# A change to a kernel

A Trainium2 kernel in Tile. Each change is traced through the code before it is run; then its result is given, and at the end why.

## The inputs

From the reference program:

~~~python
D_MODEL = 2048
BATCH = 1
SEQ = 256
DEPTH = 1
CHUNK = 64
Q_BLOCK = 128
RET_HEADS = D_MODEL // 256
RET_DK = 128
RET_DV = 128
RET_QK = RET_HEADS * RET_DK
RET_WIDTH = RET_HEADS * RET_DV
MLA_HEADS = D_MODEL // 256
MLA_NOPE = 128
MLA_ROPE = 64
MLA_DV = 128
MLA_Q_RANK = 768
MLA_KV_RANK = 512
MLA_WIDTH = MLA_HEADS * MLA_DV
MIX_WIDTH = RET_WIDTH + MLA_WIDTH
IN_SIZES = (RET_QK, RET_QK, RET_WIDTH, RET_WIDTH, MLA_Q_RANK, MLA_KV_RANK, MLA_ROPE)
IN_WIDTH = RET_QK * 2 + RET_WIDTH * 2 + MLA_Q_RANK + MLA_KV_RANK + MLA_ROPE
D_FF = 4 * D_MODEL
ROPE_BASE = 10000.0
EPS = 1e-5
DEEPNORM_ALPHA = (2.0 * DEPTH) ** 0.25
DEEPNORM_BETA = (8.0 * DEPTH) ** -0.25
kernel_name = 'hymba_retention_mla_deepnorm_block'
_drawn_inputs = setup_inputs
def setup_inputs(seed: int = 0) -> dict:
    key = jax.random.key(seed)
    ks = jax.random.split(key, 16)
    f32 = jnp.float32
    x = jax.random.normal(ks[0], (BATCH, SEQ, D_MODEL), f32)
    offset = jax.random.randint(ks[1], (BATCH, 1), 0, 1024, dtype=jnp.int32)
    positions = offset + jnp.arange(SEQ, dtype=jnp.int32)[None, :]
    col_scale = jnp.concatenate([
        jnp.ones((2 * RET_QK,), f32),
        jnp.full((RET_WIDTH,), DEEPNORM_BETA, f32),
        jnp.ones((IN_WIDTH - 2 * RET_QK - RET_WIDTH,), f32)])
    w_in = jax.random.normal(ks[2], (DEPTH, D_MODEL, IN_WIDTH), f32) * (D_MODEL ** -0.5) * col_scale
    q_norm_g = 1.0 + 0.02 * jax.random.normal(ks[3], (DEPTH, MLA_Q_RANK), f32)
    w_uq = jax.random.normal(ks[4], (DEPTH, MLA_Q_RANK, MLA_HEADS * (MLA_NOPE + MLA_ROPE)), f32) * (MLA_Q_RANK ** -0.5)
    kv_norm_g = 1.0 + 0.02 * jax.random.normal(ks[5], (DEPTH, MLA_KV_RANK), f32)
    w_uk = jax.random.normal(ks[6], (DEPTH, MLA_KV_RANK, MLA_HEADS * MLA_NOPE), f32) * (MLA_KV_RANK ** -0.5)
    w_uv = jax.random.normal(ks[7], (DEPTH, MLA_KV_RANK, MLA_HEADS * MLA_DV), f32) * (MLA_KV_RANK ** -0.5) * DEEPNORM_BETA
    ret_gn_g = 1.0 + 0.02 * jax.random.normal(ks[8], (DEPTH, RET_WIDTH), f32)
    w_out = jax.random.normal(ks[9], (DEPTH, MIX_WIDTH, D_MODEL), f32) * (MIX_WIDTH ** -0.5) * DEEPNORM_BETA
    ln1_g = 1.0 + 0.02 * jax.random.normal(ks[10], (DEPTH, D_MODEL), f32)
    ln1_b = 0.02 * jax.random.normal(ks[11], (DEPTH, D_MODEL), f32)
    w_up = jax.random.normal(ks[12], (DEPTH, D_MODEL, D_FF), f32) * (D_MODEL ** -0.5) * DEEPNORM_BETA
    w_down = jax.random.normal(ks[13], (DEPTH, D_FF, D_MODEL), f32) * (D_FF ** -0.5) * DEEPNORM_BETA
    ln2_g = 1.0 + 0.02 * jax.random.normal(ks[14], (DEPTH, D_MODEL), f32)
    ln2_b = 0.02 * jax.random.normal(ks[15], (DEPTH, D_MODEL), f32)
    return {'x': x, 'positions': positions, 'w_in': w_in, 'q_norm_g': q_norm_g, 'w_uq': w_uq,
            'kv_norm_g': kv_norm_g, 'w_uk': w_uk, 'w_uv': w_uv, 'ret_gn_g': ret_gn_g,
            'w_out': w_out, 'ln1_g': ln1_g, 'ln1_b': ln1_b, 'w_up': w_up, 'w_down': w_down,
            'ln2_g': ln2_g, 'ln2_b': ln2_b}
def setup_inputs(seed=0):
    import zlib
    import numpy as np
    out = dict(_drawn_inputs(seed))
    spreads = {}
    factors = {'q_norm_g': 8.0,
     'kv_norm_g': 8.0,
     'ret_gn_g': 34.695,
     'ln1_g': 7.81,
     'ln1_b': 7.878,
     'ln2_g': 7.739,
     'ln2_b': 7.648}
    for name, (base, spread) in spreads.items():
        noise = np.random.default_rng([zlib.crc32(name.encode()), seed]).standard_normal(out[name].shape)
        drawn = base * np.exp(spread * noise) if base else spread * noise
        out[name] = __import__('jax').numpy.asarray(drawn.astype(out[name].dtype))
    for name, factor in factors.items():
        out[name] = (out[name] * factor).astype(out[name].dtype)
    return out
~~~

## The kernel

This version passes the check below. Parts that the changes do not touch are left out, as marked.

~~~python
from contextlib import ExitStack
import numpy as np
import concourse.bass as bass
import concourse.tile as tile
from concourse import mybir
from concourse._compat import with_exitstack
F32 = mybir.dt.float32
F32R = mybir.dt.float32r
I32 = mybir.dt.int32
AF = mybir.ActivationFunctionType
ALU = mybir.AluOpType
P = 128
D = 2048
S = 256
KT = D // P
CHUNK = 64
H = 8
# ... lines 18 to 31 left out
ORDER = (tuple(range(16)), (14, 15, 11, 12, 13) + tuple(range(11)))
SEVEN = ((4, 7, 9, 12, 14, 17, 19, 22, 25, 27), (2, 4, 7, 9, 12, 14, 17, 19, 22))
STORED = (12, 9, 22, 25, 4, 7)
SEVEN_PARTS = ('s0', 's1', 'w0', 's2', 'w2', 's3', 'w1', 'w3')
X1_AT = ((1, 2), 16)
UP_STEP = 1
FIRST_SUMS = (3, 5, 6)
LATE_AT = 5
# ... lines 40 to 47 stand in the diff
UP_SEVEN = ((), (3, 5)) + 6 * (UP_PAIRS,)
NHELD = 4
STAGE_AT = 24
NSLOT = 5
X_AFTER = {0: (1, 1), 1: (2, 2), 3: (4, 4), 6: (8, 4), 10: (12, 4)}
class Cols:
    def __init__(self, pieces, width):
# ... lines 55 to 59 left out
class Job:
    def __init__(self, load, pieces, slotted):
# ... lines 62 to 64 left out
        self.slots = None
        self.left = None
        self.seven = False
        self.held = False
# ... lines 69 to 74 left out
def kernel_body(
# ... lines 76 to 81 left out
    w_ret: bass.AP,
# ... lines 83 to 85 left out
    w_out: bass.AP,
    w_up: bass.AP,
    w_down: bass.AP,
    gains: bass.AP,
    ln_rows: bass.AP,
    dec: bass.AP,
    small: bass.AP,
# ... lines 93 to 98 stand in the diff
    slab = ctx.enter_context(tc.tile_pool(name="slab", bufs=3))
    mid = ctx.enter_context(tc.tile_pool(name="mid", bufs=1))
    wraw = ctx.enter_context(tc.tile_pool(name="wraw", bufs=NRAW))
    wsp = ctx.enter_context(tc.tile_pool(name="wsp", bufs=NSLOT))
    work_cm = tc.tile_pool(name="work", bufs=1)
    work = work_cm.__enter__()
    psum = ctx.enter_context(tc.tile_pool(name="psum", bufs=4, space=bass.MemoryType.PSUM))
    def acc(name):
# ... lines 107 to 115 stand in the diff
            job = jobs[state["dma"]]
            if job.raw_user and sum(j.raw_user for j in jobs[:state["dma"] + 1]) > raws:
                break
            job.load()
            state["dma"] += 1
    def left(job):
        if job.left is None:
            job.left = list(range(len(job.pieces)))
            if job.slots is None:
                job.slots = [i if job.slotted else None for i in job.left]
        return job.left
    def next_piece(force):
        while state["job"] < len(jobs) and not left(jobs[state["job"]]):
            state["job"] += 1
        if state["job"] == len(jobs):
            return False
        job = jobs[state["job"]]
        if job.held:
            return False
        load_ahead(state["job"])
        i = job.left[0]
        if job.slots[i] is not None and not force and len(holders) >= NSLOT and not holders[-NSLOT][0]:
            loose = [p for p in job.left if job.slots[p] is None]
# ... lines 139 to 142 left out
        if job.slots[i] is not None:
            holders.append(job.free[job.slots[i]])
        job.pieces[i]()
        return True
    def use(job, n=None):
        while any(n is None or i < n for i in left(job)):
            next_piece(True)
        return Cols(job.hi, job.width), Cols(job.lo, job.width)
    def use_slot(job, w):
        while any(job.slots[i] == w for i in left(job)):
            next_piece(True)
    def free(job, pieces=None):
        for i, f in enumerate(job.free):
            if pieces is None or i in pieces:
                f[0] = True
    def raw_tile(job, name):
        job.raw = wraw.tile([P, 2048], F32, tag="raw", name=name)
        return job.raw
    def weights(src, n, name, into=None, width=1024, cuts=None):
        job = Job(None, [], into is None)
        job.width = width
        spans = list(zip(cuts, cuts[1:])) if cuts else [(0, n)]
        def load():
            raw = raw_tile(job, f"raw_{name}")
            for i, (a, b) in enumerate(spans):
                (nc.scalar if name == "mla0" and i == 0 else nc.sync).dma_start(raw[:, a:b], src[:, a:b])
        def piece(i):
            a, m = i * width, min(width, n - i * width)
            if into is None:
                hi = wsp.tile([P, 1024], F32R, tag="hi", name=f"hi_{name}_{i}")
                lo = wsp.tile([P, 1024], F32R, tag="lo", name=f"lo_{name}_{i}")
            else:
                hi, lo = into(i)
            job.hi.append(hi)
            job.lo.append(lo)
# ... lines 178 to 183 left out
        job.load = load
        job.pieces = [lambda i=i: piece(i) for i in range((n + width - 1) // width)]
        job.free = [[False] for _ in job.pieces]
        jobs.append(job)
        return job
    def other(load, pieces):
        job = Job(None, pieces, False)
        job.load = lambda: load(job)
        job.free = []
        jobs.append(job)
        return job
    side = []
    def unit(pieces=2):
        state["unit"] += 1
        for g in list(side):
            if next(g, "end") == "end":
                side.remove(g)
        for _ in range(pieces):
            if not next_piece(False):
                break
    xhl = slab.tile([P, KT, 512], F32R, tag="slab", name="xhl")
    ml = slab.tile([P, 8192], F32, tag="slab", name="ml")
    xraw = ml[:, 0:KT * S]
    mix = slab.tile([P, KT, 512], F32R, tag="slab", name="mix")
    def x_job(k0, n):
        def load(job):
            nc.sync.dma_start(xraw[:, k0 * S:(k0 + n) * S], x_t[:, k0 * S:(k0 + n) * S])
        def piece():
            v = xraw[:, k0 * S:(k0 + n) * S].rearrange("p (k t) -> p k t", k=n)
            nc.vector.tensor_copy(xhl[:, k0:k0 + n, 0:S], v)
            nc.vector.tensor_sub(xhl[:, k0:k0 + n, S:], v, xhl[:, k0:k0 + n, 0:S].bitcast(F32))
# ... lines 215 to 226 left out
    def constants():
# ... lines 228 to 234 left out
        ang = work.tile([P, 2, 96], F32, tag="q2", name="ang", bufs=2)
        kk = work.tile([P, 2, 96], F32, tag="t2", name="kk")
        for tb in range(2):
# ... lines 238 to 251 left out
    def rsqrt_eps(dst, src, n):
        t = stat.tile([P, 4], F32, tag="rs", name="rs")
        nc.vector.tensor_scalar(t[:, :n], src, EPS, None, op0=ALU.add)
        nc.gpsimd.tensor_tensor(dst, t[:, :n], mhalf[:, :n], op=ALU.pow)
    def rot(dst1, dst2, raw, cs, sn, n, w):
# ... lines 257 to 259 left out
        t = work.tile([P, 512], F32, tag="t2", name="t2")
# ... lines 261 to 265 left out
    def xstat(accs, steps, widths, first, last, tb, banks=None):
        for i, (hl, kt, hi, lo, off) in enumerate(steps):
            h = hl[:, kt, tb * P:(tb + 1) * P]
            l = hl[:, kt, S + tb * P:S + (tb + 1) * P]
            for x_part, w_part, fst, lst in ((h, hi, True, False), (h, lo, False, False), (l, hi, False, True)):
                a = off
                for j, w in enumerate(widths):
                    if banks is None or j in banks:
                        nc.tensor.matmul(accs[j][:, :w], x_part, w_part[:, a:a + w],
                                         start=first and fst and i == 0,
                                         stop=last and lst and i == len(steps) - 1)
                    a += w
    extra = {}
# ... lines 279 to 285 left out
    def weights_pair(name, load, half, columns, sums=None, seven=False, into=None):
        job = Job(None, [], into is None or None in into)
        def shaped(t, like):
            return t if len(like.shape) == 2 else t.rearrange("p (f c) -> p f c", c=P)
        def split(i, src, n=1024):
            if into is None or into[i] is None:
                hi = wsp.tile([P, 1024], F32R, tag="hi", name=f"hi_{name}_{i}")
                lo = wsp.tile([P, 1024], F32R, tag="lo", name=f"lo_{name}_{i}")
            else:
                o = into[i] * 2048
                hi, lo = extra["sx"][:, o:o + 1024], extra["sx"][:, o + 1024:o + 2048]
# ... lines 297 to 304 left out
        def first():
            a, b, t13 = columns(job, extra["t13"])
# ... lines 307 to 309 left out
        def second():
            b12, b22 = half(job, 0, 4, 8), half(job, 1, 4, 8)
            nc.vector.tensor_sub(b12, b22, shaped(extra["t13"][:, 0:512], b22))
        def third():
            b21 = half(job, 1, 0, 4)
            nc.vector.tensor_sub(shaped(extra["t4"], b21), b21, half(job, 0, 4, 8))
        job.load = lambda: load(job)
        job.seven = seven
        if not seven:
            job.pieces = [lambda e=e: split(e, half(job, e, 0, 8)) for e in range(2)]
            job.slots = [e if into is None or into[e] is None else None for e in range(2)]
        else:
            parts = {"s0": token_part, "s1": first, "s2": second, "s3": third,
                     "w0": lambda: split(0, half(job, 1, 0, 8)), "w1": lambda: split(1, half(job, 0, 0, 8)),
                     "w2": lambda: split(2, extra["t13"]), "w3": lambda: split(3, extra["t4"], 512)}
            job.pieces = [parts[p] for p in SEVEN_PARTS]
            job.slots = [int(p[1]) if p[0] == "w" else None for p in SEVEN_PARTS]
        job.hi, job.lo = [None] * 4, [None] * 4
        job.free = [[False] for _ in range(4 if seven else 2)]
        jobs.append(job)
# ... lines 330 to 332 left out
    def seven_products(job, x, k, sums, cb, mb, first, last, done=None):
        for a, w, o, pb, alone in ((("x", 1, 0), 0, 0, cb[0][0], False), (("s", 3), 0, 512, cb[0][1], False),
                                   (("s", 0), 2, 0, mb[2], True), (("s", 2), 2, 512, mb[3], True),
                                   (("x", 0, 0), 1, 0, mb[0], True), (("s", 1), 1, 512, mb[1], True),
                                   (("x", 1, 1), 3, 0, cb[1][0], False)):
            use_slot(job, w)
            if a[0] == "x":
                h, l = (x[:, k + a[1], i * S + a[2] * P:i * S + (a[2] + 1) * P] for i in range(2))
            else:
                h, l = (sums[:, a[1], i] for i in range(2))
            hi, lo = job.hi[w][:, o:o + 512], job.lo[w][:, o:o + 512]
            for x_part, w_part, fst, lst in ((h, hi, True, False), (h, lo, False, False), (l, hi, False, True)):
                nc.tensor.matmul(pb, x_part, w_part, start=alone and first and fst, stop=alone and last and lst)
            if o or w == 3:
                free(job, (w,))
                if done and w == 1:
                    side.append(done)
                unit()
    x_job(0, 1)
    j_mla, j_ret, j_out = [], [], []
    for k in range(KT):
        j_mla.append(weights(w_mla[k], NMLA, f"mla{k}", cuts=(0, 512, 1024, NMLA) if k < 2 else None))
        if k in X_AFTER:
            x_job(*X_AFTER[k])
    def half_pair(name, src, seven):
        def load(job):
            nc.sync.dma_start(raw_tile(job, f"raw_{name}"), src)
        def half(job, e, i, j):
            return job.raw[:, e * 1024 + i * P:e * 1024 + j * P]
        def columns(job, t):
            return (job.raw.rearrange("p (e j c) -> p e j c", e=2, j=2)[:, :, 1],
# ... lines 364 to 378 stand in the diff
            nc.vector.tensor_add(st[:, 0], r0[:, P:], r1[:, P:])
            nc.vector.tensor_sub(st[:, 2], r0[:, 0:P], r0[:, P:])
            nc.vector.tensor_sub(st[:, 1], st[:, 0], r0[:, 0:P])
            nc.vector.tensor_sub(st[:, 3], r1[:, 0:P], st[:, 1])
            yield
            nc.scalar.copy(v[:, :, 0], st)
# ... lines 385 to 389 left out
    j_qk = [weights(w_qk[h], 1280, f"qk{h}") for h in range(H)]
# ... lines 391 to 393 left out
    def staged_out(i):
        def into(j):
            if i == 0:
                t = work.tile([P, 2048], F32R, tag="big", name=f"wsx{j}", bufs=2)
                return t[:, 0:1024], t[:, 1024:2048]
            if "out" not in staged:
                staged["out"] = slab.tile([P, 8192], F32R, tag="slab", name="wst")
            o = (2 * i - 2 + j) * 2048
            return staged["out"][:, o:o + 1024], staged["out"][:, o + 1024:o + 2048]
        return into
# ... lines 404 to 410 stand in the diff
        j_out.append(row)
    norm_rows = {}
    def row_job(i):
        def load(job):
            norm_rows[i] = raw_tile(job, f"row{i}")
            nc.sync.dma_start(norm_rows[i], ln_rows[i:i + 1].partition_broadcast(P))
        other(load, [])
    def x1_job(half):
        a = half * 1024
        rows = []
        def load(job):
            rows.append(raw_tile(job, f"x1row{half}"))
# ... lines 423 to 425 left out
        def piece(i, tb):
            c = xt[:, tb, a:a + 1024]
# ... lines 428 to 430 left out
    def up_pair(b, kp):
        def load(job):
            raw = raw_tile(job, f"raw_wu{b}_{kp}")
            nc.sync.dma_start(raw.rearrange("p (f c) -> p f c", f=8),
                              w_up[8 * b:8 * b + 8, :, kp * 256:(kp + 1) * 256].rearrange("f p c -> p f c"))
        def half(job, e, i, j):
# ... lines 437 to 441 left out
        return weights_pair(f"wu{b}_{kp}", load, half, columns, None, kp in UP_SEVEN[b])
    def down_pair(p, pair, into=None, seven=None):
        def load(job):
            raw = raw_tile(job, f"raw_wd{p}_{pair}")
            nc.sync.dma_start(raw.rearrange("p (e c) -> p e c", e=2),
                              w_down[2 * pair:2 * pair + 2, :, p * 1024:(p + 1) * 1024].rearrange("e p c -> p e c"))
        def half(job, e, i, j):
            return job.raw[:, e * 1024 + i * P:e * 1024 + j * P]
        def sums():
            k = 2 * pair
            r0, r1 = (rr[k // 32][:, k % 32 + e] for e in range(2))
            st = spare_flat[:, seven * 512:(seven + 1) * 512].rearrange("p (i c) -> p i c", i=4)
            return token_sums(r0, r1, st, sums_of(seven, pair))
# ... lines 455 to 457 left out
        return weights_pair(f"wd{p}_{pair}", load, half, columns, None if seven is None or p == 1 and pair in STORED else sums, seven is not None, into)
    def sums_of(q, pair):
        q = 2 + STORED.index(pair) if pair in STORED else q
        return sums_view(extra["sx"][:, q * 1024:(q + 1) * 1024])
# ... lines 462 to 464 left out
    for b in range(1, 8):
        j_block.append([])
        for kp in range(8):
            j_block[b].append(up_pair(b, kp))
            if (b, kp) == X1_AT[0]:
# ... lines 470 to 472 left out
    for p in range(2):
        for n, pair in enumerate(pairs[p]):
            if p == 1 and n == X1_AT[1]:
                x1_job(1)
            if p == 0 or n < 32 - NHELD:
                j_down[p][pair] = down_pair(p, pair, None, SEVEN[p].index(n) % 2 if n in SEVEN[p] else None)
# ... lines 479 to 483 left out
    j_down[0][pairs[0][SEVEN[0][0]]].held = True
# ... lines 485 to 487 left out
    am = [[acc("m0"), acc("m1"), bank("m2")], [acc("m3"), acc("m4"), bank("m5")]]
# ... lines 489 to 491 left out
    qnT = ml[:, 0:2048].rearrange("p (h t) -> p h t", h=H)
    knT = ml[:, 2048:4096].rearrange("p (h t) -> p h t", h=H)
# ... lines 494 to 499 left out
    for kt in range(KT):
        hi, lo = use(j_mla[kt])
        last = kt == KT - 1
        if kt < 2:
            for fst, lst, w_part, halves in ((True, False, hi, (0, S)), (False, True, lo, (0,))):
                for j, w in enumerate(MW):
                    for tb in range(2):
                        for o in halves:
                            nc.tensor.matmul(am[tb][j][:, :w], xhl[:, kt, o + tb * P:o + (tb + 1) * P],
                                             w_part[:, j * 512:j * 512 + w],
                                             start=kt == 0 and fst and o == 0, stop=False)
        if kt >= 2:
            order = [(some, tb) for some in (((0, 1), (2,)) if kt % 2 == 0 else ((2,), (0, 1))) for tb in range(2)]
            for some, tb in sorted(order, key=lambda o: o[1]) if last else order:
                xstat(am[tb], [(xhl, kt, hi, lo, 0)], MW, False, last, tb, banks=some)
        for tb in range(2):
            if last:
                cp = nc.scalar.copy if tb == 0 else nc.vector.tensor_copy
                for b, w in enumerate(MW):
                    cp(lat[:, tb, b * 512:b * 512 + w], am[tb][b][:, :w])
        free(j_mla[kt])
        if kt == 5:
            side.append(constants())
        if kt == RET_SUMS_AT:
            side.append(ret_token_sums())
        unit(3)
    lhl = mid.tile([P, 10, 512], F32R, tag="mid", name="lhl")
    def latent_norm():
        mvs = []
        for tb in range(2):
# ... lines 530 to 538 left out
            mvs.append(mv)
            yield
        rss = []
        for tb in range(2):
# ... lines 543 to 546 left out
            rs = stat.tile([P, 2], F32, tag="rstd2", name="rstd2")
            rsqrt_eps(rs, ms, 2)
            rss.append(rs)
        yield
        for tb in range(2):
# ... lines 552 to 554 left out
        pk = bank("pk")
# ... lines 556 to 560 left out
        for kp in range(5):
            pt = bank(f"lt{kp}")
            for j in range(2):
                for tb in range(2):
                    nc.tensor.transpose(pt[:, j * S + tb * P: j * S + (tb + 1) * P],
                                        lat[:, tb, (2 * kp + j) * P:(2 * kp + j + 1) * P], ident)
            for j in range(2):
                k = 2 * kp + j
                g = gn[:, GQ + k:GQ + k + 1]
                nc.scalar.activation(lhl[:, k, 0:S], pt[:, j * S:(j + 1) * S], AF.Copy, scale=g)
                nc.vector.scalar_tensor_tensor(lhl[:, k, S:], pt[:, j * S:(j + 1) * S], g,
# ... lines 572 to 603 stand in the diff
        nc.vector.tensor_add(raws[1], raws[0], p6)
        nc.vector.tensor_add(vg[:, 0], raws[1], p5)
        yield
        nc.vector.tensor_add(raws[1], raws[1], p7)
# ... lines 608 to 629 stand in the diff
        def turn(tb):
# ... lines 631 to 651 stand in the diff
            for i in range(2):
                for tb in range(2):
                    nc.tensor.transpose(pt[:, i * S + tb * P:i * S + (tb + 1) * P],
                                        qk[tb][:, 2 * i + j].rearrange("p a w -> p (a w)"), ident)
            t = work.tile([P, 512], F32, tag="q2", name="qkT", bufs=2)
            nc.scalar.copy(t, pt)
            qkT.append(t)
        def scores(j):
            t = qkT[j]
            ps = bank(f"ps{c}{j}")
            nc.tensor.matmul(ps[:, 0:256], t[:, 256:384], t[:, 0:256], start=True, stop=True)
            nc.tensor.matmul(ps[:, 256:384], t[:, 384:512], t[:, 128:256], start=True, stop=True)
            sT = work.tile([P, 384], F32, tag="at", name="sT", bufs=2)
            nc.vector.tensor_mul(sT[:, 0:256], ps[:, 0:256], dc[:, j])
            nc.vector.tensor_mul(sT[:, 256:384], ps[:, 256:384], dc[:, j, 0:128])
            sTs.append(sT)
        def values(j, po):
            sT = sTs[j]
            o0 = po[:, j * P:(j + 1) * P]
            o1 = po[:, S + j * P:S + (j + 1) * P]
            v0 = vg[:, 0, j * P:(j + 1) * P]
            v1 = vg[:, 1, j * P:(j + 1) * P]
            nc.tensor.matmul(o0, sT[:, 0:128], v0, start=True, stop=True)
            nc.tensor.matmul(o1, sT[:, 128:256], v0, start=True, stop=False)
            nc.tensor.matmul(o1, sT[:, 256:384], v1, start=False, stop=True)
        transposes(0)
        yield
        transposes(1)
        scores(0)
        yield
        scores(1)
        po = bank(f"po{c}")
        values(0, po)
        yield
        values(1, po)
        st = stat.tile([P, 5, 6], F32, tag="st", name="st")
        mv = stat.tile([P, 4, 2], F32, tag="mv4", name="mv4")
        for g in range(4):
            nc.vector.bn_stats(st[:, g], po[:, g * P:(g + 1) * P])
        for g in range(4):
            nc.vector.bn_aggr(mv[:, g], st[:, g])
        rs = stat.tile([P, 4], F32, tag="rstd4", name="rstd4")
        rsqrt_eps(rs, mv[:, :, 1], 4)
        yield
        on = work.tile([P, 2, 256], F32, tag="t2", name="on")
        for g in range(4):
            tb, j = divmod(g, 2)
            nc.vector.tensor_scalar(on[:, tb, j * P:(j + 1) * P], po[:, g * P:(g + 1) * P],
                                    mv[:, g, 0:1], rs[:, g:g + 1], op0=ALU.subtract, op1=ALU.mult)
        nc.vector.tensor_mul(on, on, sg)
        yield
        yield
        pt = bank(f"pm{c}")
        for j in range(2):
            for tb in range(2):
                nc.tensor.transpose(pt[:, j * S + tb * P:j * S + (tb + 1) * P],
                                    on[:, tb, j * P:(j + 1) * P], ident)
        for j in range(2):
            k = 2 * c + j
            g = gn[:, GRET + k:GRET + k + 1]
            nc.scalar.activation(mix[:, k, 0:S], pt[:, j * S:(j + 1) * S], AF.Copy, scale=g)
            nc.vector.scalar_tensor_tensor(mix[:, k, S:], pt[:, j * S:(j + 1) * S], g,
                                           mix[:, k, 0:S].bitcast(F32), op0=ALU.mult, op1=ALU.subtract)
    ret_proj(0, ret_attn)
    def q_rope(pq):
        raw = knT.rearrange("p h t -> p (h t)")[:, 0:1024].rearrange("p (b c) -> p b c", b=2)
        rqo = knT.rearrange("p h t -> p (h t)")[:, 1024:2048].rearrange("p (b h a w) -> p b h a w", b=2, h=8, a=2)
        for tb in range(2):
            nc.scalar.copy(raw[:, tb], pq[tb][0])
        for tb in range(2):
# ... lines 722 to 724 left out
        for gp in range(2):
            pt = bank(f"pqt{gp}")
            for j in range(2):
                for tb in range(2):
                    g = 2 * gp + j
                    nc.tensor.transpose(pt[:, j * S + tb * P:j * S + (tb + 1) * P],
                                        rqo[:, tb, 2 * g:2 * g + 2].rearrange("p a b w -> p (a b w)"), ident)
            nc.scalar.copy(qrT[:, 2 * gp:2 * gp + 2], pt.rearrange("p (g t) -> p g t", g=2))
            yield
    pq = [[bank("pq0")], [bank("pq1")]]
    for g in range(2):
        hi, lo = use(j_qr[g])
        for tb in range(2):
            xstat(pq[tb], [(lhl, 3 * g + j, hi, lo, j * 512) for j in range(3)], (512,), g == 0, g == 1, tb)
        free(j_qr[g])
        if g == 1:
            side.append(q_rope(pq))
        unit()
    pv = [[acc(f"pv{tb}{j}") for j in range(2)] for tb in range(2)]
    for g in range(2):
        hi, lo = use(j_uv[g])
        for tb in range(2):
            xstat(pv[tb], [(lhl, 6 + 2 * g + j, hi, lo, j * 1024) for j in range(2)], (512, 512),
# ... lines 748 to 753 left out
            unit()
    def wstat_hi(pb, hl, k0, ks, hi, off, first, last=False):
        for i in ks:
            a = off + i * P
            nc.tensor.matmul(pb, hi[:, a:a + P], hl[:, k0 + i], start=first and i == ks[0],
# ... lines 759 to 764 left out
    extra["t13"] = work.tile([P, 1024], F32, tag="t13", name="rt13")
    for h in range(H):
        hi, lo = use(j_qk[h])
        if h == RET_FREE_AT:
            extra["t4"] = work.tile([P, 512], F32, tag="qk", name="rt4", bufs=2)
            j_ret[1][RET_SEVEN[1][0]].held = False
        parts = [(dst, k0, n, off, bank(f"pu{h}_{k0}")) for dst, k0, n, off in ((qnT, 0, 6, 0), (knT, 6, 4, 768))]
        for dst, k0, n, off, pb in parts:
            wstat_hi(pb, lhl, k0, range(n), hi, off, True)
        for dst, k0, n, off, pb in parts:
            wstat_lo(pb, lhl, k0, range(n), lo, off, True)
            nc.scalar.copy(dst[:, h], pb[:, S:])
# ... lines 777 to 785 stand in the diff
            q = slice(tb * P, (tb + 1) * P)
            nc.tensor.matmul(ps[:, lo_:hi_], qnT[:, h, q], knT[:, h, 0:n], start=True, stop=False)
            nc.tensor.matmul(ps[:, lo_:hi_], qrT[:, h // 2, q], kr[:, 0:n], start=False, stop=True)
        sm = att[:, h % 2]
        diag = ps.rearrange("p (b c) -> p b c", c=P)[:, 0:3:2]
        nc.vector.tensor_add(diag, diag, mask.unsqueeze(1).broadcast_to([P, 2, P]))
        mx = stat.tile([P, 2], F32, tag="mx", name="mx")
        nc.vector.reduce_max(mx[:, 0:1], ps[:, 0:128], axis=mybir.AxisListType.X)
        nc.vector.reduce_max(mx[:, 1:2], ps[:, 128:384], axis=mybir.AxisListType.X)
# ... lines 795 to 797 left out
        nc.scalar.activation(sm[:, 0:128], ps[:, 0:128], AF.Exp, bias=mx[:, 0:1], scale=SCALE,
                             accum_out=sums[:, 0:1])
        nc.scalar.activation(sm[:, 128:384], ps[:, 128:384], AF.Exp, bias=mx[:, 1:2], scale=SCALE,
                             accum_out=sums[:, 1:2])
        nc.vector.reciprocal(sums, sums)
        nc.vector.tensor_scalar(sm[:, 0:128], sm[:, 0:128], sums[:, 0:1], None, op0=ALU.mult)
# ... lines 804 to 830 stand in the diff
        if scaled:
            nc.vector.tensor_add(c, c, pb)
        else:
# ... lines 834 to 849 stand in the diff
                if half == 0 and i == KT // 2 - 1:
                    for j in range(2):
                        residual(tb, j, ao[tb][j], st1[tb])
                if tb == 1:
                    free(j_out[half][i])
                unit()
# ... lines 856 to 862 left out
    for i in range(3):
        w_staged += out_steps(1, KT // 2 - 3 + i)
    x1hl = slab.tile([P, KT, 512], F32R, tag="slab", name="x1hl")
    pts = {}
    xf = work.tile([P, 2, 4, P], F32, tag="xf", name="xf")
# ... lines 868 to 871 left out
    def n_norm(tb, ks):
        c = xt[:, tb, ks[0] * P:(ks[-1] + 1) * P]
        nc.vector.tensor_scalar(c, c, mvs[tb][:, 0:1], rss[tb], op0=ALU.subtract, op1=ALU.mult)
    def n_trans(tb, ks):
        pt = bank(f"x1t{tb}{ks[0]}")
        for i, k in enumerate(ks):
            pts[tb, k] = pt[:, i * P:(i + 1) * P]
            nc.tensor.transpose(pts[tb, k], xt[:, tb, k * P:(k + 1) * P], ident)
# ... lines 880 to 893 left out
    first_pb = [acc(f"up{ft}") for ft in range(NSPLIT)]
    def up_half(tb, ks, fts=range(NSPLIT)):
        t = slice(tb * P, (tb + 1) * P)
        for ft in fts:
            if ft == len(first_pb):
                first_pb.append(acc(f"up{ft}"))
# ... lines 900 to 905 left out
    def up_lo(ks, fts=range(NSPLIT)):
        for ft in fts:
            hi, lo = use(j_up[ft], (ks[-1] + 8) // 8)
            for k in ks:
                nc.tensor.matmul(first_pb[ft][:, 0:S], lo[:, k * P:(k + 1) * P], x1hl[:, k, 0:S],
                                 start=False, stop=k == KT - 1)
    def out_bank(tb, j, part=slice(0, 6), last=True):
        xstat(ao[tb], w_staged[part], (512, 512), False, last, tb, banks=(j,))
    out_bank(0, 0)
    residual(0, 2, ao[0][0], st1[0])
    unit()
    out_bank(0, 1)
    residual(0, 3, ao[0][1], st1[0])
    stats(0, st1[0])
    unit(1)
# ... lines 921 to 931 left out
    residual(1, 2, ao[1][0], st1[1])
# ... lines 933 to 944 left out
    residual(1, 3, ao[1][1], st1[1])
# ... lines 946 to 985 left out
    unit(2)
# ... lines 987 to 995 left out
    ut = work.tile([P, 512], F32, tag="ut", name="ut")
# ... lines 997 to 1003 left out
    def r_split(b, keep=None):
        if keep is None:
            t = work.tile([P, 4, 512], F32R, tag="big", name="rhl", bufs=2)
        else:
            t = extra["sx"][:, (keep + 1) * 2048:(keep + 2) * 2048].rearrange("p (k t) -> p k t", k=4)
# ... lines 1009 to 1014 left out
    unit(4)
    extra["t13"] = work.tile([P, 1024], F32, tag="xf", name="t13")
    extra["t4"] = ut
    up_sums = []
    for i in range(2):
        t = work.tile([P, 2048], F32R, tag="big", name=f"us{i}", bufs=2)
        up_sums += [sums_view(t[:, a:a + 1024]) for a in (0, 1024)]
    rest = []
    def pair_sums(i):
# ... lines 1024 to 1027 left out
        rest.append(token_sums(xs[:, 0], xs[:, 1], st, up_sums[i]))
    def late_sums():
        for n in UP_PAIRS:
            if n not in FIRST_SUMS:
                pair_sums(UP_PAIRS.index(n))
                yield
                rest.pop()()
    for ft in range(NSPLIT, NFT):
        hi, lo = use(j_up[ft])
        if ft > NSPLIT:
            pb = acc(f"up{ft}") if ft % 2 else bank(f"up{ft}")
        else:
            pb = first_pb[ft]
        for p in range(ft == NSPLIT, 2):
# ... lines 1042 to 1048 left out
            if p == 1:
# ... lines 1050 to 1052 left out
                if 0 <= ft - 3 < 3:
                    pair_sums(UP_PAIRS.index(FIRST_SUMS[ft - 3]))
            unit()
    gathered = [rr[1][:, 24 + 2 * i:26 + 2 * i].rearrange("p f t -> p (f t)") for i in range(4)]
    def pair_products(job, x, k, cb, first, last, done=None):
        for e in range(2):
            use_slot(job, e)
            hi, lo = Cols(job.hi, 1024), Cols(job.lo, 1024)
            for tb in range(2):
                xstat(cb[tb], [(x, k + e, hi, lo, e * 1024)], (512, 512), first and e == 0, last and e == 1, tb)
                if tb == 1:
                    free(job, (e,))
                elif done and e == 1:
                    side.append(done)
                unit()
    def up_gather(mb):
        g = gathered
        nc.scalar.copy(g[0], mb[0])
        nc.scalar.copy(g[1], mb[1])
        yield
        nc.vector.tensor_add(g[1], g[1], g[0])
        nc.scalar.copy(g[3], mb[2])
        nc.scalar.copy(g[2], mb[3])
# ... lines 1076 to 1080 left out
    def up_finish(b, cb, tag, seven):
        r = rr[b // 4][:, b % 4 * 8:b % 4 * 8 + 8]
        own = r.rearrange("p f t -> p (f t)")
        for i in range(4):
            g, pb = gathered[i], cb[i // 2][i % 2]
            if not seven:
# ... lines 1087 to 1093 left out
            if i == HOLD_STEP and b < 7:
                j_block[b + 1][UP_HOLD].held = False
            yield
        for _ in range(UP_WAIT):
# ... lines 1098 to 1103 left out
        for i in range(4):
            pts.append(tag(f"ut{b}{i}"))
# ... lines 1106 to 1116 left out
    for b in range(1, 8):
        tag, other_tag = (bank, acc) if b % 2 else (acc, bank)
        cb = [[tag(f"u{b}{tb}{j}") for j in range(2)] for tb in range(2)]
        mb = None
        for n in range(8):
            job = j_block[b][n]
            if n == 7 and b < 7:
                j_block[b + 1][UP_HOLD].held = True
            if b == 1 and n == LATE_AT:
                side.append(late_sums())
            if b == 7 and n == 7:
                r_split(0)
            if n in UP_SEVEN[b]:
                if mb is None:
                    mb = [other_tag(f"v{b}{j}") for j in range(4)]
                last = n == UP_SEVEN[b][-1]
                seven_products(job, x1hl, 2 * n, up_sums[UP_PAIRS.index(n)], cb, mb, n == UP_SEVEN[b][0], last,
                               up_gather(mb) if last else None)
# ... lines 1135 to 1137 left out
    extra["sx"] = slab.tile([P, 8192], F32R, tag="slab", name="sx")
    j_down[0][pairs[0][SEVEN[0][0]]].held = False
    st2 = [stat.tile([P, 4, 6], F32, tag=f"ln{tb}", name=f"lm{tb}", bufs=1) for tb in range(2)]
    u, v = spare_flat[:, 0:512], spare_flat[:, 512:]
    def col(tb, j):
        return xt[:, tb, j * 512:(j + 1) * 512]
    def add_sums(p, mb):
        p1, p6, p5, p7 = mb
# ... lines 1146 to 1161 left out
        if p == 1:
# ... lines 1163 to 1165 left out
            xb = work.tile([P, 2, 512], F32R, tag="xf", name="xb")
            nc.scalar.copy(xb[:, 0], c)
            nc.vector.tensor_sub(xb[:, 1], c, xb[:, 0].bitcast(F32))
            for _ in range(12):
# ... lines 1170 to 1173 left out
        for tb in range(2):
# ... lines 1175 to 1177 left out
    for p in range(2):
        cb = [[(acc, bank)[p](f"d{p}{tb}{j}") for j in range(2)] for tb in range(2)]
        mb = None
        for n, pair in enumerate(pairs[p][:32 if p == 0 else 32 - NHELD]):
# ... lines 1182 to 1190 left out
            if n in SEVEN[p]:
                if mb is None:
                    mb = [(bank, acc)[p](f"s{p}{j}") for j in range(4)]
                seven_products(j_down[p][pair], rhls[b], pair % 2 * 2, sums_of(SEVEN[p].index(n) % 2, pair), cb, mb,
                               n == SEVEN[p][0], n == SEVEN[p][-1],
                               add_sums(p, mb) if n == SEVEN[p][-1] else None)
            else:
                pair_products(j_down[p][pair], rhls[b], pair % 2 * 2, cb, n == 0, p == 0 and n == 31)
        if p == 0:
            side.append(residuals(cb))
# ... lines 1201 to 1206 left out
    def down_bank(tb, j, part=slice(0, 8)):
        xstat(cb[tb], w_staged[part], (512, 512), False, part.stop == 8, tb, banks=(j,))
    def finish(tb, a, b):
        cs = slice(a, b)
        c = xt[:, tb, cs]
# ... lines 1212 to 1214 left out
    def centred(tb, j, src):
        cs = slice(j * 512, (j + 1) * 512)
        nc.vector.scalar_tensor_tensor(xt[:, tb, cs], src, mvs[tb][:, 0:1], g2[:, cs],
# ... lines 1218 to 1220 left out
    for part in (slice(0, 4), slice(4, 8)):
        for j in range(2):
            down_bank(0, j, part)
            if part.stop == 8:
                residual(0, 2 + j, cb[0][j], st2[0], True)
    stats(0, st2[0])
    last = acc("last")
# ... lines 1228 to 1245 left out
    def shifted(j, a, b, queue=nc.sync):
        cs = slice(j * 512 + a, j * 512 + b)
        c = xt[:, 1, cs]
# ... lines 1249 to 1259 left out
def _layouts(inp):
# ... lines 1261 to 1265 left out
    r["x_t"] = np.ascontiguousarray(x.reshape(S, KT, P).transpose(2, 1, 0).reshape(P, KT * S))
    r["pos"] = np.ascontiguousarray(a["positions"][0].reshape(2, P).T)
    w = a["w_in"][0]
    r["w_mla"] = np.ascontiguousarray(w[:, 4096:].reshape(KT, P, NMLA))
    chunks = []
    for c in range(4):
        cols = []
        for half in range(2):
            for base in (0, 1024):
                for h in (2 * c, 2 * c + 1):
                    o = base + h * P + half * 64
# ... lines 1277 to 1315 left out
def kernel(**inputs):
# ... lines 1317 to 1321 left out
    for name in _ORDER:
        arr = r[name]
        arrays[f"in_{name}"] = arr
        args.append(nc.dram_tensor(f"in_{name}", arr.shape, mybir.dt.from_np(arr.dtype), kind="ExternalInput").ap())
    args.append(nc.dram_tensor("out_0", (S, D), F32, kind="ExternalOutput").ap())
# ... lines 1327 to 1330 left out
~~~

## The check

Each version is built for the chip and then run in the instruction-level simulator with its race detector on. The run must end, and the outputs must be finite and agree with the reference within bounds. A version can fail by a data race, a semaphore race, a deadlock, NaN or inf, wrong values, a read of memory that it has not written, or a refusal by the build. The simulator fills memory that was never written with NaN and refuses most reads of bytes that still belong to an earlier tile. Tile gives a tile its slot at its first write; tiles of one tag take their slots in the order in which the code first writes them, while other ready work may be reordered; a deadlock over slots is found when the kernel is built.

## Change 1, to the kernel above

~~~diff
--- before.py
+++ after.py
@@ -40,8 +40,13 @@
 UP_HOLD = 1
 HOLD_STEP = 0
 UP_WAIT = 1
-RET_SEVEN = ((), (1, 2, 4, 5), (), ())
-RET_ROWS = (14, 12, 6, 4)
+RET_SEVEN = ((), (1, 2, 4, 5), (5, 6), (6,))
+RET_ORDER = (tuple(range(8)), tuple(range(8)), (0, 1, 2, 3, 6, 4, 5, 7), (0, 1, 2, 3, 6, 5, 4, 7))
+SUMS_KEPT = {1: 12, 2: 4, 4: 6, 5: 14}
+OUT_ORDER = ((0, 1, 2, 4, 5, 6, 7, 3), (4, 5, 6, 7, 0, 1, 2, 3))
+X_LOAD = (1, 5)
+PAUSE = (7, 9)
+HEADS_AT = (2, 4)
 RET_FREE_AT = 3
 RET_SUMS_AT = 4
 UP_PAIRS = (2, 3, 5, 6)
@@ -93,6 +98,7 @@
     out: bass.AP,
 ):
     nc = tc.nc
+    x_flat = x.rearrange("p b c -> p (b c)")
     ctx.enter_context(tc.manual_schedule())
     stat = ctx.enter_context(tc.tile_pool(name="stat", bufs=2))
     const = ctx.enter_context(tc.tile_pool(name="const", bufs=1))
@@ -107,9 +113,10 @@
         return psum.tile([P, 512], F32, tag="acc", name=name)
     def bank(name):
         return psum.tile([P, 512], F32, tag="wk", name=name)
+    wk = bank
     jobs = []
     holders = []
-    state = {"dma": 0, "job": 0, "unit": 0}
+    state = {"dma": 0, "job": 0, "unit": 0, "pause": 0, "heads": 0}
     def load_ahead(upto):
         raws = sum(j.raw_user for j in jobs[:upto]) + NRAW
         while state["dma"] < len(jobs):
@@ -364,15 +371,14 @@
                     job.raw[:, 0:1024].rearrange("p (j c) -> p j c", j=2), t.rearrange("p (j c) -> p j c", j=2))
         return weights_pair(name, load, half, columns, None, seven)
     def ret_jobs(c):
-        j_ret.append([half_pair(f"ret{c}_{kp}", w_ret[c, kp], kp in RET_SEVEN[c]) for kp in range(KT // 2)])
-        for kp in RET_SEVEN[c][:1]:
-            j_ret[c][kp].held = True
-    ret_pairs = sorted({kp for some in RET_SEVEN for kp in some})
+        j_ret.append([half_pair(f"ret{c}_{kp}", w_ret[c, kp], n in RET_SEVEN[c]) for n, kp in enumerate(RET_ORDER[c])])
+        if c == 1:
+            j_ret[c][RET_SEVEN[c][0]].held = True
     def ret_sums(kp):
-        k = RET_ROWS[ret_pairs.index(kp)]
+        k = SUMS_KEPT[kp]
         return sums_view(mix[:, k:k + 2].rearrange("p k t -> p (k t)"))
     def ret_token_sums():
-        for kp in ret_pairs:
+        for kp in SUMS_KEPT:
             st = work.tile([P, 4, P], F32, tag="qk", name="st", bufs=2)
             r0, r1 = (xraw[:, k * S:(k + 1) * S] for k in (2 * kp, 2 * kp + 1))
             v = ret_sums(kp)
@@ -404,7 +410,7 @@
     for half in range(2):
         row = []
         for i in range(KT // 2):
-            kp = (i + H // 2) % (KT // 2)
+            kp = OUT_ORDER[half][i]
             n = i - (KT // 2 - 3)
             row.append(weights(w_out[half, kp], 2048, f"wo{half}{kp}",
                                into=staged_out(n) if half and n >= 0 else None))
@@ -572,32 +578,45 @@
                                                lhl[:, k, 0:S].bitcast(F32), op0=ALU.mult, op1=ALU.subtract)
             yield
     side.append(latent_norm())
+    def pause(level):
+        while state["pause"] >= level:
+            yield
+    BANKS = (acc, acc, bank, acc, bank)
+    def spare_bank(c):
+        return acc if BANKS[c] is bank else bank
     def ret_proj(c, attn):
-        ac = [[acc(f"r{c}_{tb}{j}") for j in range(2)] for tb in range(2)]
+        ac = [[BANKS[c](f"r{c}_{tb}{j}") for j in range(2)] for tb in range(2)]
         pre = []
         mb = None
         seven = RET_SEVEN[c]
-        for kp in range(KT // 2):
-            job = j_ret[c][kp]
-            if kp in seven:
+        started = state["unit"]
+        for n, kp in enumerate(RET_ORDER[c]):
+            job = j_ret[c][n]
+            if n in seven:
                 if mb is None:
-                    mb = [bank(f"rs{c}_{j}") for j in range(4)]
-                seven_products(job, xhl, 2 * kp, ret_sums(kp), ac, mb, kp == seven[0], kp == seven[-1],
-                               ret_gather(c, mb, pre) if kp == seven[-1] else None)
+                    mb = [spare_bank(c)(f"rs{c}_{j}") for j in range(4)]
+                seven_products(job, xhl, 2 * kp, ret_sums(kp), ac, mb, n == seven[0], n == seven[-1],
+                               ret_gather(c, mb, pre) if n == seven[-1] else None)
                 continue
             for tb in range(2):
                 hi, lo = use(job)
                 steps = [(xhl, 2 * kp + j, hi, lo, j * 1024) for j in range(2)]
-                xstat(ac[tb], steps, (512, 512), kp == 0, kp == KT // 2 - 1, tb)
+                xstat(ac[tb], steps, (512, 512), n == 0, n == KT // 2 - 1, tb)
                 if tb == 1:
                     free(job)
-                if tb == 0 and kp == KT // 2 - 1:
+                if tb == 0 and n == KT // 2 - 1:
                     side.insert(0, attn(c, ac, pre))
+                if c > 1 and seven:
+                    state["pause"] = sum(state["unit"] - started >= at for at in PAUSE)
                 unit()
     def ret_gather(c, mb, pre):
         p1, p6, p5, p7 = mb
-        raws = [work.tile([P, 512], F32, tag="q2", name="qkr", bufs=2) for _ in range(2)]
-        vg = work.tile([P, 2, 512], F32, tag="vg", name="vg")
+        if c == 1:
+            raws = [work.tile([P, 512], F32, tag="q2", name="qkr", bufs=2) for _ in range(2)]
+            vg = work.tile([P, 2, 512], F32, tag="vg", name="vg")
+        else:
+            kept = extra["kept"].rearrange("p (a b c) -> p a b c", a=2, b=2)
+            raws, vg = [kept[:, 0, 0], kept[:, 0, 1]], kept[:, 1]
         pre += [raws, vg]
         nc.scalar.copy(raws[0], p1)
         yield
@@ -608,22 +627,22 @@
         nc.vector.tensor_add(vg[:, 1], raws[1], p5)
         pre.append(True)
         yield
-        if c == 1:
-            side.append(mla_heads())
     def ret_attn(c, ac, pre):
         dc = ml[:, 7680:8192].rearrange("p (h q) -> p h q", h=2)
         nc.sync.dma_start(dc, dec[:, 2 * c:2 * c + 2])
         qk = []
         while RET_SEVEN[c] and len(pre) < 3:
             yield
-        if not pre:
+        part = pre
+        if c != 1:
             pre = ([work.tile([P, 512], F32, tag="q2", name="qkr", bufs=2) for _ in range(2)],
                    work.tile([P, 2, 512], F32, tag="vg", name="vg"))
         raws, vg = pre[:2]
+        bank = spare_bank(c + 1) if c else wk
         def take(tb):
             if RET_SEVEN[c]:
-                nc.vector.tensor_add(raws[tb], raws[tb], ac[tb][0])
-                nc.vector.tensor_add(vg[:, tb], vg[:, tb], ac[tb][1])
+                nc.vector.tensor_add(raws[tb], part[0][tb], ac[tb][0])
+                nc.vector.tensor_add(vg[:, tb], part[1][:, tb], ac[tb][1])
             else:
                 nc.scalar.copy(raws[tb], ac[tb][0])
                 nc.scalar.copy(vg[:, tb], ac[tb][1])
@@ -631,21 +650,23 @@
             o = work.tile([P, 4, 2, 64], F32, tag="qk", name="qk", bufs=2)
             rot(o[:, :, 0], o[:, :, 1], raws[tb], cos[:, tb, 0:64], sin[:, tb, 0:64], 4, 64)
             qk.append(o)
+        sg = vg[:, :, 256:512]
         take(0)
         yield
         if RET_SEVEN[c]:
             take(1)
+            state["pause"] = 0
             turn(0)
         else:
             turn(0)
             take(1)
         yield
         turn(1)
-        yield
-        sg = vg[:, :, 256:512]
+        if not c:
+            yield
         nc.scalar.activation(sg, sg, AF.Silu)
-        yield
-        yield
+        for _ in range(2 if c else 2):
+            yield
         qkT, sTs = [], []
         def transposes(j):
             pt = bank(f"pt{c}{j}")
@@ -777,9 +798,12 @@
             nc.vector.tensor_add(dst[:, h], dst[:, h], pb[:, 0:S])
         free(j_qk[h])
         unit()
-    att = mid.tile([P, 4, 384], F32, tag="mid", name="att")
+    xm = mid.tile([P, 5120], F32, tag="mid", name="xm")
+    att = xm[:, 3584:].rearrange("p (a c) -> p a c", a=4)
+    extra["kept"] = xm[:, 0:2048]
     def mla_attn(h):
-        ps = bank(f"pms{h}")
+        yield from pause(1)
+        ps = state["bank"](f"pms{h}")
         kr = krT[:, h % 2]
         for tb, lo_, hi_ in ((0, 0, 128), (1, 128, 384)):
             n = hi_ - lo_
@@ -804,27 +828,37 @@
         nc.vector.tensor_scalar(sm[:, 128:384], sm[:, 128:384], sums[:, 1:2], None, op0=ALU.mult)
         yield
         yield
-        pt = bank(f"pmt{h}")
+        yield from pause(2)
+        pt = state["bank"](f"pmt{h}")
         for i in range(3):
             nc.tensor.transpose(pt[:, i * P:(i + 1) * P], sm[:, i * P:(i + 1) * P], ident)
         pT = att[:, 2 + h % 2]
         nc.scalar.copy(pT, pt[:, 0:384])
         yield
-        po = bank(f"pmo{h}")
+        yield from pause(2)
+        po = state["bank"](f"pmo{h}")
         nc.tensor.matmul(po[:, 0:256], vv[:, 0, h * P:(h + 1) * P], pT[:, 0:256], start=True, stop=False)
         nc.tensor.matmul(po[:, 128:256], vv[:, 1, h * P:(h + 1) * P], pT[:, 256:384], start=False, stop=True)
         nc.scalar.copy(mix[:, H + h, 0:S], po[:, 0:S])
         nc.vector.tensor_sub(mix[:, H + h, S:], po[:, 0:S], mix[:, H + h, 0:S].bitcast(F32))
-    def mla_heads():
-        for h in range(H):
+    def mla_heads(first):
+        for _ in range(HEADS_AT[first]):
+            yield
+        for h in range(first, H, 2):
             yield from mla_attn(h)
+            state["heads"] += 1
     for c in range(1, 4):
+        state["bank"] = spare_bank(c)
+        if c == 2:
+            extra["t4"] = xm[:, 2048:2560]
+            for first in range(2):
+                side.append(mla_heads(first))
         ret_proj(c, ret_attn)
-    xm = mid.tile([P, 5120], F32, tag="mid", name="xm")
+    state["bank"] = spare_bank(4)
+    state["pause"] = 1
     xt = xm[:, 0:2 * D].rearrange("p (b c) -> p b c", b=2)
     spare_flat = xm[:, 2 * D:]
     spare = spare_flat.rearrange("p (b i c) -> p b i c", b=2, i=4)
-    nc.sync.dma_start(xt, x)
     st1 = [stat.tile([P, 4, 6], F32, tag=f"ln{tb}", name=f"ln{tb}", bufs=1) for tb in range(2)]
     def residual(tb, j, pb, st, scaled=False):
         c = xt[:, tb, j * 512:(j + 1) * 512]
@@ -834,16 +868,21 @@
             nc.vector.scalar_tensor_tensor(c, c, ALPHA, pb, op0=ALU.mult, op1=ALU.add)
         nc.vector.bn_stats(st[:, j], c)
     def out_steps(half, i):
-        kp = (i + H // 2) % (KT // 2)
+        kp = OUT_ORDER[half][i]
         hi, lo = use(j_out[half][i])
         return [(mix, 2 * kp + j, hi, lo, j * 1024) for j in range(2)]
     for half in range(2):
-        ao = [[acc(f"o{half}{tb}{j}") for j in range(2)] for tb in range(2)]
+        ao = [[(bank, acc)[half](f"o{half}{tb}{j}") for j in range(2)] for tb in range(2)]
         for i in range(KT // 2 - 3 * half):
             if half == 1 and i == 0:
                 assert not side
+                assert state["heads"] == H
                 work_cm.__exit__(None, None, None)
                 work = ctx.enter_context(tc.tile_pool(name="work2", bufs=1))
+            if half == 0 and i in X_LOAD:
+                a = (0, 3072, 4096)
+                n = X_LOAD.index(i)
+                nc.sync.dma_start(xm[:, a[n]:a[n + 1]], x_flat[:, a[n]:a[n + 1]])
             steps = out_steps(half, i)
             for tb in range(2):
                 xstat(ao[tb], steps, (512, 512), i == 0, half == 0 and i == KT // 2 - 1, tb)
~~~

### Trace

1. Hunks in order.
 - Constants: `RET_SEVEN` gains (5, 6) for c=2 and (6,) for c=3, now positions in `RET_ORDER`. `SUMS_KEPT` gives mix rows for sums. `OUT_ORDER`, `X_LOAD`, `PAUSE` and `HEADS_AT` are new.
 - `x_flat`: a flat view of x. `wk` is another name for `bank`, and `state` gains pause and heads.
 - `ret_jobs` and `ret_sums` index by position n; only c=1 is held.
 - Output projection rows follow `OUT_ORDER`.
 - `BANKS`/`spare_bank` alternate PSUM tags acc and wk between projections. `ret_proj` counts units into `state["pause"]`.
 - `ret_gather` uses `extra["kept"]` when c is not 1. `ret_attn` adds from `part` into its own tiles.
 - `xm` (mid tag, 5120 floats) moves up and holds att, kept and t4.
 - Two head generators with pauses replace one. x loads in two DMAs at i=1 and i=5. Half 0's `ao` moves to wk.

2. Sums. Is each sum read before its mix row is overwritten? Rows: kp1 at 12-13, kp2 at 4-5, kp4 at 6-7, kp5 at 14-15, pairwise disjoint. c=1 uses kp 1, 2, 4, 5. In c=2, positions 5 and 6 are kp 4 and 5; in c=3, position 6 is kp 4. Rows 4-5 are written by `ret_attn(2)`, after c=1. Rows 6-7 are written by `ret_attn(3)`, after position 6 of c=3. Rows 12-15 belong to heads 4 to 7, whose times follow in step 5.

3. The job side agrees: `w_ret[c, kp]` is loaded at list index n, `job = j_ret[c][n]` reads it back, and x is taken at `2 * kp`. Accumulation starts at `n == 0` and stops at `n == 7`, both ordinary in every c. For c=3 the sole seven has first and last both true, so `start=alone and first and fst` opens each of the four extra banks and `lst` closes it.

4. PSUM tags, four tiles each. c=1: ac acc, mb wk. c=2: ac wk, mb acc. c=3: ac acc, mb wk. Out half 0: ao wk. `ret_attn(c)` uses `spare_bank(c + 1)`: acc, wk, acc for c=1, 2, 3, the tag the following projection's ac leaves alone. Can mb's four tiles meet an open side tile and lock? Call c=2's units m0, m1, ... `ret_attn(1)` does `take(0)` and `take(1)` in c=1's last two units, turn(1) in m0, transposes(0) in m2, scores(1) with po in m4, `on` in m6 and its last tile `pm` in m8. mb begins after m9, so that client has closed.

5. Heads. Lines 795 to 797 are left out, so a yield there is unknown; both cases are run. Generator 0 starts at m2, generator 1 at m4. At m7 the pause is 1 and at m9 it is 2, since it is set before `unit()` from `state["unit"] - started`.
 - With a yield: head 0 ps m2, pt m5, po m6, head 2 ps m6, softmax m7; its pt meets `pause(2)` at m9. Head 1 ps m4, pt m7, po m8; head 3 stops at `pause(1)`.
 - Without: head 0 po m5, head 2 ps m5, po m8, head 4 stopped; head 1 po m7, head 3 stopped.
 Either way no head tile is open when mb takes acc. The most held together before that is po plus two ps plus one short-lived tile, four.

6. Seven products do not update the pause, so does it lapse? It stays 2 through positions 5 and 6 (eight units); at position 7 the count is 18, again 2. At c=3's first unit the count is 0, and `ret_attn(2)`, at the front of `side`, runs `take(1)` before the heads resume. `state["bank"]` is read after `yield from pause(2)`, so a resumed head takes wk. The old ac of c=2 was drained just before. The same counts hold in c=3: `ret_attn(2)` ends at m9, mb begins after m11, heads are stopped by then. Heads 4 to 7 thus finish in c=3 or later, behind c=2's read of rows 14-15, which closes step 2.

7. c=3 also starts ac in acc at once. The gather of c=2 runs its three parts in the w1 unit, the w3 unit and position 7's first unit, so mb's reads precede that first write. Out half 0 likewise starts in wk after c=3's gather.

8. kept is xm 0:2048, t4 2048:2560, att 3584:5120 = 4*384 floats. These are disjoint. `lhl` in the same single mid slot has its last use in the `j_qk` loop, before any write of xm. The rearrangement gives [2, 2, 512] per partition, so `kept[:, 1]` has vg's shape. c=2's kept is last read at c=3's m0, ahead of c=3's gather writes. Each `tensor_add` in `take` has a single PSUM input, within the Trainium skill's limit of one tensor input from PSUM for VectorE.

9. Does a c=2 seven piece use the old rt4, whose tag qk is reused by `turn`? The first is five jobs into c=2. With `NSLOT` 5, lookahead at the end of c=1 covers at most five slotted pieces, under three ordinary jobs. t4 is switched to xm before `ret_proj(2)`, so no.

10. The x loads. At i=1 the DMA covers 0:3072, over kept and t4. `ret_attn(3)`: `take(0)` is in c=3's last unit; `take(1)` is in the first unit of out i=0, where it also clears the `state["pause"] = 1` set after the loop. kept's last read thus precedes i=1 in program order and Tile orders the write after it. The i=5 load 3072:4096 overlaps att. Head 6 ends and head 7 starts in unit 0 or earlier; head 7's po falls by unit 4, while i=5 follows ten units. The residuals of half 0 touch columns up to 3072 and half 1's rest lie in the second load. The flat view suits the former `dma_start(xt, x)` shape; the layout line for x is left out.

11. Order of mix reads. Half 0 uses kp 4 to 7 at i=3 to 6, after heads end at unit 4 at the latest, before i=3 begins after six units. kp 3 comes at i=7; `ret_attn(3)` writes rows 6-7 at unit 9, before fourteen units have passed. Half 1's order equals the old `(i + 4) % 8`. Both assertions, `not side` and `heads == H`, hold after sixteen units.

12. Remaining tiles: `sm` and `pT` go by `h % 2`, and each generator owns one parity. mx has two slots for two heads. vg of c=2 is first written after `ret_attn(1)` ended at m8; c=3's vg after `ret_attn(2)`. dc is reloaded only after the previous attention has finished.

13. Weighing: no fault was found. The riskiest new access is mb taking all four tiles of a tag that heads also use; `yield from pause(2)` with the counts 7 and 9 closes it. What remains is hidden lines, chiefly x's layout and the head's yields. The forecast is a pass.

Verdict before the run: it passes the check (chance of passing: 82 in 100).

### Result

The version passed the check. It also gave the right result on a Trainium2 chip.

## Why change 1 passed

A near version deadlocked:

~~~text
DeadlockException: Deadlock detected!
Tile xm_2792 (needed by I-2793, InstDMACopy from kernel.py::849) is waiting for a slot of tag 'mid' of pool 'mid' (bufs=1); all of that tag's slots are held by att_1577.
If the tiles on a line above must be live at the same time, raise bufs= for their tag or give some of them another tag.
  line 1349, in kernel: with tile.TileContext(nc) as tc:
~~~

From that version to this one (the hunks that bear on the fault; 12 others are left out):

~~~diff
--- before.py
+++ after.py
@@ -794,10 +799,10 @@
         free(j_qk[h])
         unit()
-    att_all = mid.tile([P, 4096], F32, tag="mid", name="att")
-    att = att_all[:, 0:1536].rearrange("p (a c) -> p a c", a=4)
-    extra["kept"] = att_all[:, 1536:3584]
+    xm = mid.tile([P, 5120], F32, tag="mid", name="xm")
+    att = xm[:, 3584:].rearrange("p (a c) -> p a c", a=4)
+    extra["kept"] = xm[:, 0:2048]
     def mla_attn(h):
         yield from pause(1)
-        ps = bank(f"pms{h}")
+        ps = state["bank"](f"pms{h}")
         kr = krT[:, h % 2]
         for tb, lo_, hi_ in ((0, 0, 128), (1, 128, 384)):
@@ -832,20 +837,27 @@
         yield
         yield from pause(2)
-        po = bank(f"pmo{h}")
+        po = state["bank"](f"pmo{h}")
         nc.tensor.matmul(po[:, 0:256], vv[:, 0, h * P:(h + 1) * P], pT[:, 0:256], start=True, stop=False)
         nc.tensor.matmul(po[:, 128:256], vv[:, 1, h * P:(h + 1) * P], pT[:, 256:384], start=False, stop=True)
         nc.scalar.copy(mix[:, H + h, 0:S], po[:, 0:S])
         nc.vector.tensor_sub(mix[:, H + h, S:], po[:, 0:S], mix[:, H + h, 0:S].bitcast(F32))
-    def mla_heads():
-        for h in range(H):
+    def mla_heads(first):
+        for _ in range(HEADS_AT[first]):
+            yield
+        for h in range(first, H, 2):
             yield from mla_attn(h)
+            state["heads"] += 1
     for c in range(1, 4):
+        state["bank"] = spare_bank(c)
+        if c == 2:
+            extra["t4"] = xm[:, 2048:2560]
+            for first in range(2):
+                side.append(mla_heads(first))
         ret_proj(c, ret_attn)
-        extra["t4"] = att_all[:, 3584:4096]
-    xm = mid.tile([P, 5120], F32, tag="mid", name="xm")
+    state["bank"] = spare_bank(4)
+    state["pause"] = 1
     xt = xm[:, 0:2 * D].rearrange("p (b c) -> p b c", b=2)
     spare_flat = xm[:, 2 * D:]
     spare = spare_flat.rearrange("p (b i c) -> p b i c", b=2, i=4)
-    nc.sync.dma_start(xt, x)
     st1 = [stat.tile([P, 4, 6], F32, tag=f"ln{tb}", name=f"ln{tb}", bufs=1) for tb in range(2)]
     def residual(tb, j, pb, st, scaled=False):
@@ -861,10 +873,15 @@
         return [(mix, 2 * kp + j, hi, lo, j * 1024) for j in range(2)]
     for half in range(2):
-        ao = [[acc(f"o{half}{tb}{j}") for j in range(2)] for tb in range(2)]
+        ao = [[(bank, acc)[half](f"o{half}{tb}{j}") for j in range(2)] for tb in range(2)]
         for i in range(KT // 2 - 3 * half):
             if half == 1 and i == 0:
                 assert not side
+                assert state["heads"] == H
                 work_cm.__exit__(None, None, None)
                 work = ctx.enter_context(tc.tile_pool(name="work2", bufs=1))
+            if half == 0 and i in X_LOAD:
+                a = (0, 3072, 4096)
+                n = X_LOAD.index(i)
+                nc.sync.dma_start(xm[:, a[n]:a[n + 1]], x_flat[:, a[n]:a[n + 1]])
             steps = out_steps(half, i)
             for tb in range(2):
~~~

The easiest place to break was the one slot of tag `mid`. The kernel before the change first wrote `xm` only after `ret_proj(3)`; there `att` serves the heads alone, and their last access comes before that write.

The near version kept two tiles in that slot. `att_all` held the scores, `extra["kept"]` and t4; `xm` was allocated after the loop and first written at once by `nc.sync.dma_start(xt, x)`. In the printed version `ret_attn(3)` takes its second half, `part[0][tb]` and `part[1][:, tb]`, only in the output projection's first unit, and heads may run there too; the near version's own constants are not printed. The message shows that `att_all` still held the slot at the first write of `xm`, so it had accessors after that write. The message states the rule: `xm_2792`, needed by I-2793, waits for a slot of `mid` (bufs=1) held by `att_1577`. I-2793 is that DMA: counted from the hunk header, line 849 of the near version is `nc.sync.dma_start(xt, x)`. The build found this, so no program reached a chip.

This version allocates one `xm = mid.tile([P, 5120]...)` before the heads and makes att, kept and t4 views of it, so no second slot is needed. Sharing bytes then needs the loads late. `X_LOAD` puts 0:3072 at i=1, after kept's last read in unit 0, and 3072:4096, which overlaps att from 3584, at i=5, ten units in, after head 7 by unit 4.

The trace in hindsight. The forecast was right. Steps 8 and 10 decided it: disjoint views of one tile, and loads issued after the last reads of kept and att. Step 13 ranked the PSUM banks riskier; the near version broke in the `mid` slot instead.

Step 10 is false in "half 1's rest lie in the second load": half 1's tb 0 columns are 1024:2048, in the first load; only tb 1's 3072:4096 are in the second. Both loads precede the residuals.

Step 1 is false in "`ret_jobs` and `ret_sums` index by position n": `ret_sums` still takes kp and looks up `SUMS_KEPT[kp]`; only the jobs go by position. Step 2 uses the rows by kp, so nothing else changes.

Step 5 is false in "po plus two ps": with its assumed yield, head 0's score bank spans m2 to m3, head 1's m4 to m5 and head 2's m6 to m7, so one at a time. The bound of four still holds.

Steps 5, 9 and 10 leaned on left-out lines. The pass settles the x layout and heads doubts.

To carry over. When a change lets generators run on past the first write of another tile in a bufs=1 tag, list every accessor of the old tile after that write. If the two are merged into one tile, check each load into shared columns against the last read of the views there.
